# Two-layer HGRN and mLSTM backbone with adaptive modulation and mixture-of-experts

A Trainium2 kernel in Tile, and a series of changes to it. Each change is traced through the code, then its result is given.

Weights stream from DRAM in pieces. In the mixers' gemms `stage` loads them, `split` makes a float32r high part on ScalarE and a low part on VectorE, and TensorE accumulates three products per piece in PSUM banks of tag `mm`, which has three slots. Each mixer runs two groups `g` of four heads through `hgrn`, `silu_gate`, `mlstm_in`, `out_gate` and `mlstm`, keeps the gated results in `ya` and `yb`, and merges them after the loop. The second layer ends in a mixture of eight experts taken two at a time: `gather` selects token rows with one-hot matmuls, and the expert loop scatters results back through `selT` into `acc`. Data dependences order the engines, and tiles of one tag share a fixed number of slots, so when all of them are taken a new tile's first write waits until an earlier tile of that tag has had its last read.

## The inputs

The reference program's inputs, by name, type and shape:

~~~text
x_prompt: float32 [1, 128, 1024]
x_sample: float32 [1, 128, 1024]
c: float32 [1, 1024]
state_hgrn: float32 [1, 2, 2, 8, 128, 128]
state_mlstm_C: float32 [1, 2, 2, 8, 128, 128]
state_mlstm_n: float32 [1, 2, 2, 8, 128]
state_mlstm_m: float32 [1, 2, 2, 8]
c_ctx: float32 [1024]
w_ada: float32 [2, 1024, 6144]
b_ada: float32 [2, 6144]
w_in: float32 [2, 1024, 10272]
b_in: float32 [2, 10272]
hgrn_lb_raw: float32 [2, 2, 1024]
hgrn_norm_g: float32 [2, 128]
conv_w: float32 [2, 3, 3, 1024]
conv_b: float32 [2, 1024]
w_mq: float32 [2, 8, 128, 128]
w_mk: float32 [2, 8, 128, 128]
mlstm_fbias: float32 [2, 2, 8]
mlstm_norm_g: float32 [2, 128]
w_branch_a: float32 [2, 1024, 1024]
w_branch_b: float32 [2, 1024, 1024]
w_out: float32 [2, 1024, 1024]
ln1_g: float32 [2, 1024]
ln1_b: float32 [2, 1024]
ln2_g: float32 [2, 1024]
ln2_b: float32 [2, 1024]
ffn_w1: float32 [1, 1024, 2816]
ffn_w3: float32 [1, 1024, 2816]
ffn_w2: float32 [1, 2816, 1024]
moe_router_w: float32 [1, 1024, 8]
moe_router_b: float32 [1, 8]
moe_w1: float32 [1, 8, 1024, 2816]
moe_w3: float32 [1, 8, 1024, 2816]
moe_w2: float32 [1, 8, 2816, 1024]
~~~

## The kernel

This version passes the check below. Parts that the changes do not touch are left out, as marked.

~~~python
from contextlib import ExitStack
import concourse.bass as bass
import concourse.tile as tile
from concourse import mybir
from concourse._compat import with_exitstack
F32 = mybir.dt.float32
F32R = mybir.dt.float32r
I32 = mybir.dt.int32
AF = mybir.ActivationFunctionType
ALU = mybir.AluOpType
AX = mybir.AxisListType
PSUM = bass.MemoryType.PSUM
D = 1024
T = 128
NL = 2
H = 8
DH = 128
GW = 64
DFF = 2816
NE = 8
KT = D // 128
ALPHA = (2 * NL) ** 0.25
LN_EPS = 1e-5
HN_EPS = 1e-6
C_Q, C_FF, C_FB, C_I, C_G = 0, 1024, 2048, 3072, 4096
C_QK, C_V, C_O, C_GT, C_MA, C_MB = 5120, 6144, 7168, 8192, 8224, 9248
HC = 8
HO = HC * T
def cap(t, off, dims):
    a = t[:]
    return bass.AP(tensor=a.tensor, offset=a.offset + off,
                   ap=[list(a.ap[0])] + [list(d) for d in dims])
@with_exitstack
def backbone(ctx, tc, x_prompt, x_sample, c, state_hgrn, state_mlstm_C, state_mlstm_n, state_mlstm_m,
# ... lines 35 to 39 left out
    V, S, G, PE = nc.vector, nc.scalar, nc.gpsimd, nc.tensor
    act = S.activation
    def tt(out, a, b, op):
        V.tensor_tensor(out, a, b, op=op)
    def mm(out, lhsT, rhs, start=True, stop=True, pos=None):
        kw = {} if pos is None else {"tile_position": pos}
        PE.matmul(out, lhsT, rhs, start=start, stop=stop, skip_group_check=True, **kw)
    const = ctx.enter_context(tc.tile_pool(name="const", bufs=1))
    base = ctx.enter_context(tc.tile_pool(name="base", bufs=1))
    def rows_of(ap1d, n):
        return ap1d.rearrange("(r p) -> r p", p=128) if n is None else ap1d
    def bcast_row(ap1d, n):
        return bass.AP(tensor=ap1d.tensor, offset=ap1d.offset, ap=[[0, 128], [1, n]])
    ident = const.tile([128, 128], F32, name="ident")
# ... lines 54 to 56 left out
    ones = const.tile([128, 128], F32, name="ones")
    G.memset(ones, 1.0)
    xor = const.tile([128, 32], I32, name="xor")
    colx = const.tile([128, 32], I32, name="colx")
# ... lines 61 to 64 left out
    lmask = const.tile([128, 5, 32], I32, name="lmask")
    for l in range(5):
        V.tensor_scalar(lmask[:, l], xor, 1 << l, None, op0=ALU.is_ge)
    row8 = const.tile([8, 8, 128], F32R, name="row8")
    V.tensor_copy(row8, ident[0:8, 0:8, None].to_broadcast([8, 8, 128]))
    selc = const.tile([128, 2], F32, name="selc")
# ... lines 71 to 73 left out
    x = base.tile([128, 2, D], F32, name="x")
    def slot8(shape, name):
        return base.tile(shape, F32, tag="p8", name=name)
# ... lines 77 to 79 left out
    wp = dense.enter_context(tc.tile_pool(name="wp", bufs=1))
    ht = dense.enter_context(tc.tile_pool(name="ht", bufs=1))
    mmp = dense.enter_context(tc.tile_pool(name="mmp", bufs=1, space=PSUM))
    adp = dense.enter_context(tc.tile_pool(name="adp", bufs=1, space=PSUM))
    def bank(shape):
        return mmp.tile(shape, F32, tag="mm", name="mm", bufs=3)
    def rows_to_cols(pieces, name):
        n = sum(r for _, r in pieces)
        st = wp.tile([128, 128], F32, tag="rows", name="rows", bufs=1)
        at = 0
        for ap, r in pieces:
            nc.sync.dma_start(out=st[at:at + r, :], in_=ap)
            at += r
        ps = bank([128, 128])
        PE.transpose(ps[:, :n], st[:n, :], ident[:n, :n])
        out = const.tile([128, n], F32, name=name)
        S.copy(out, ps[:, :n])
        return out
    def r128(ap1d):
        return ap1d.rearrange("(r p) -> r p", p=128)
# ... lines 100 to 108 left out
    actT = const.tile([128, KT, 32], F32, name="actT")
    G.memset(actT, 0.0)
    csig = const.tile([128, 16], F32, name="csig")
# ... lines 112 to 115 left out
    lbm = const.tile([128, 2, 8], F32, name="lbm")
    lbe = const.tile([128, 2, 2, 8], F32, name="lbe")
    lb = const.tile([128, 2, 8], F32, name="lb")
    oml = const.tile([128, 2, 8], F32, name="oml")
# ... lines 120 to 130 left out
    def stage(src, r0, nk, c0, n):
        st = wp.tile([128, nk, n], F32, tag="ws", name="ws", bufs=3)
        nc.sync.dma_start(out=st, in_=src[r0:r0 + nk * 128, c0:c0 + n].rearrange("(k p) n -> p k n", p=128))
        return st
    def split(st, shape):
        hi = wp.tile(shape, F32R, tag="wh", name="wh", bufs=3)
        S.copy(hi, st)
        lo = wp.tile(shape, F32R, tag="wl", name="wl", bufs=3)
        tt(lo, st, hi.bitcast(F32), ALU.subtract)
        return hi, lo
    def load_w(src, r0, nk, c0, n):
        return split(stage(src, r0, nk, c0, n), [128, nk, n])
    KC = 2
    def gemm_fm(src, c0, n, rhs, r0=0, bank=bank):
        K = len(rhs)
        nj = (n + 127) // 128
        banks = [bank([128, 2, 256]) for _ in range((nj + 1) // 2)]
        for kq in range(0, K, KC):
            hi, lo = load_w(src, r0 + kq * 128, KC, c0, n)
            for j in range(nj):
                w = min(128, n - j * 128)
                o = banks[j // 2][0:w, j % 2, :]
                for k in range(KC):
                    rh, rl = rhs[kq + k]
                    first = kq + k == 0 and j % 2 == 0
                    wh, wl = hi[:, k, j * 128:j * 128 + w], lo[:, k, j * 128:j * 128 + w]
                    mm(o, wh, rh, first, False)
                    mm(o, wh, rl, False, False)
                    mm(o, wl, rh, False, kq + k == K - 1)
        chunk_done()
        return banks
    def gemm_tm(src, c0, n, rhs, r0=0):
        K = len(rhs)
# ... lines 164 to 176 left out
    def chunk_done():
        if todo:
            nxt = todo.pop(0)
            if nxt:
                ada(*nxt)
    mod = [const.tile([128, 48, 2], F32, name=f"mod{l}") for l in range(NL)]
    def ada(l, cc, pool=None):
        ps = adp.tile([128, 512], F32, tag="ad", name="ad")
        n = KT if pool else 2
        for kq in range(0, KT, n):
            st = (pool or wp).tile([128, n, 512], F32, tag="wa", name="wa", bufs=4 if pool else 2)
# ... lines 188 to 193 left out
        part = wp.tile([128, 512], F32, tag="part", name="part", bufs=1)
        S.copy(part, ps)
        pf = adp.tile([128, 4, 2], F32, tag="ad", name="adT")
# ... lines 197 to 200 left out
    def mod_gb(l, which, g, b):
        sh, sc = mod[l][:, 24 * which:24 * which + 8], mod[l][:, 24 * which + 8:24 * which + 16]
        gs = const.tile([128, 8, 2], F32, name=f"gs{l}{which}")
        bs = const.tile([128, 8, 2], F32, name=f"bs{l}{which}")
        V.tensor_scalar(gs, sc, 1.0, None, op0=ALU.add)
        if g is None:
            V.tensor_copy(bs, sh)
        else:
            tt(bs, gs, b[:, :, None].to_broadcast([128, 8, 2]), ALU.mult)
            tt(bs, bs, sh, ALU.add)
            tt(gs, gs, g[:, :, None].to_broadcast([128, 8, 2]), ALU.mult)
        return gs, bs
    def rsqrt(pool, src, n, mul, eps):
        v = pool.tile([128, n], F32, tag="rs_v", name="rs_v", bufs=2)
        y = pool.tile([128, n], F32, tag="rs_y", name="rs_y", bufs=2)
        t = pool.tile([128, n], F32, tag="rs_t", name="rs_t", bufs=2)
# ... lines 217 to 240 left out
    def act_split(pool, src, shape, tag, name, bufs=1):
        hi = pool.tile(shape, F32R, tag=tag + "h", name=name + "h", bufs=bufs)
        lo = pool.tile(shape, F32R, tag=tag + "l", name=name + "l", bufs=bufs)
        S.copy(hi, src)
        tt(lo, src, hi.bitcast(F32), ALU.subtract)
        return hi, lo
    def make_hT(pool, tag, src, gs, bs):
        hm = pool.tile([128, KT, 2, 128], F32, tag=tag, name="hm")
        modulate(src, gs, bs, hm)
        hi = ht.tile([128, KT, 256], F32R, tag="hTh", name="hTh", bufs=1)
        lo = ht.tile([128, KT, 256], F32R, tag="hTl", name="hTl", bufs=1)
        for q in range(2):
            s = slice(4 * q, 4 * q + 4)
            f = hm[:, s].rearrange("p k r t -> p k (r t)")
            S.copy(hi[:, s], f)
            tt(lo[:, s], f, hi[:, s].bitcast(F32), ALU.subtract)
        return hm, [(hi[:, k], lo[:, k]) for k in range(KT)]
    def gate_rows(pool, tag, l, at, bufs=1):
        gb = pool.tile([128, 2, D], F32, tag=tag, name="gb", bufs=bufs)
        for tr in range(2):
            for q4 in range(2):
                ps = bank([128, 4, 128])
                for k in range(4):
                    mm(ps[:, k], mod[l][:, at + q4 * 4 + k, tr:tr + 1].to_broadcast([128, 128]), ident)
                S.copy(gb[:, tr, q4 * 512:q4 * 512 + 512], ps.rearrange("p k t -> p (k t)"))
        return gb
    def layer_norm(small, pre):
        for tr in range(2):
            st = small.tile([128, 2, 6], F32, tag="ln_st", name="ln_st", bufs=2)
            mv = small.tile([128, 2], F32, tag="ln_mv", name="ln_mv", bufs=2)
            for q in range(2):
                V.bn_stats(st[:, q], pre[:, tr, q * 512:q * 512 + 512])
            V.bn_aggr(mv, st)
            rstd = rsqrt(small, mv[:, 1:2], 1, 1.0, LN_EPS)
            V.tensor_scalar(pre[:, tr], pre[:, tr], mv[:, 0:1], rstd, op0=ALU.subtract, op1=ALU.mult)
    def norm_rows(pool, tag, g, b, bufs=1):
        gb = pool.tile([128, 2, D], F32, tag=tag, name="ngb", bufs=bufs)
        nc.sync.dma_start(out=gb[:, 0], in_=bcast_row(g, D))
        nc.sync.dma_start(out=gb[:, 1], in_=bcast_row(b, D))
        return gb
    def affine(dst, src, gb):
        for tr in range(2):
            tt(dst[:, tr], src[:, tr], gb[:, 0], ALU.mult)
            tt(dst[:, tr], dst[:, tr], gb[:, 1], ALU.add)
    def mixer(l, src, gs, bs, mx, sm, hp, mp):
        _, rhs = make_hT(mx, "AQ", src, gs, bs)
        W = w_in[l]
        bi = v1[l]
        def bias_rows(c0):
            bt = mx.tile([128, 512], F32, tag="bb", name="bb", bufs=1)
            nc.sync.dma_start(out=bt, in_=bcast_row(b_in[l, c0:c0 + 512], 512))
            return bt
        grow = {}
        def gates():
            gh, gl = load_gate_w(W)
            pg = mp.tile([32, 256], F32, tag="mp", name="pg")
# ... lines 297 to 301 left out
            g32 = mx.tile([32, 256], F32, tag="acc", name="g32", bufs=2)
            S.copy(g32, pg)
            bg = sm.tile([8, 4], F32, name="bg")
            nc.sync.dma_start(out=bg, in_=b_in[l, C_GT:C_GT + 32].rearrange("(g h) -> h g", h=8))
            fb = sm.tile([8, 2], F32, name="fb")
            nc.sync.dma_start(out=fb, in_=mlstm_fbias[l].rearrange("d h -> h d"))
            m0 = sm.tile([8, 2], F32, name="m0")
            nc.sync.dma_start(out=m0, in_=state_mlstm_m[0, l].rearrange("d h -> h d"))
            m0c = sm.tile([128, 16], F32, name="m0c")
# ... lines 311 to 313 left out
            ig = mx.tile([8, 2, 2, 128], F32, tag="qk", name="ig", bufs=2)
            fg = mx.tile([8, 2, 2, 128], F32, tag="qk", name="fg", bufs=2)
            for w, dst in ((0, ig), (1, fg)):
                pw = mp.tile([8, 2, 256], F32, tag="mp", name="pw")
# ... lines 318 to 323 left out
            t1 = mx.tile([8, 2, 2, 128], F32, tag="w", name="t1", bufs=2)
            t2 = mx.tile([8, 2, 2, 128], F32, tag="w", name="t2", bufs=2)
# ... lines 326 to 330 left out
            Fc, M = t1, mx.tile([8, 2, 2, 128], F32, tag="kts", name="M", bufs=2)
# ... lines 332 to 342 left out
            EM = t2
            tt(EM, Fc, M, ALU.add)
            mT = sm.tile([8, 2], F32, name="mT")
# ... lines 346 to 351 left out
            Mh = sm.tile([8, 512], F32R, name="Mh")
            Ml = sm.tile([8, 512], F32R, name="Ml")
# ... lines 354 to 359 left out
            pc = mp.tile([128, 10, 8], F32, tag="mp", name="pc")
# ... lines 361 to 365 left out
            colsb = sm.tile([128, 10, 8], F32, name="colsb")
            V.tensor_copy(colsb, pc)
            n16 = mx.tile([16, 128], F32, tag="Co", name="n16", bufs=2)
            nc.sync.dma_start(out=n16, in_=state_mlstm_n[0, l].rearrange("d h k -> (d h) k"))
            pn0 = mp.tile([128, 2, 8], F32, tag="mp", name="pn0")
            PE.transpose(pn0.rearrange("p d h -> p (d h)"), n16, ident[0:16, 0:16])
            n0 = sm.tile([128, 2, 8], F32, name="n0")
            V.tensor_copy(n0, pn0)
            grow.update(n0=n0, Mh=Mh, Ml=Ml, col=colsb, m0c=m0c)
        def load_gate_w(W):
            st = mx.tile([128, KT, 32], F32, tag="acc", name="gws", bufs=2)
            nc.sync.dma_start(out=st, in_=W[:, C_GT:C_GT + 32].rearrange("(k p) n -> p k n", p=128))
            hi = mx.tile([128, KT, 32], F32R, tag="ca", name="gwh", bufs=2)
            lo = mx.tile([128, KT, 32], F32R, tag="ca", name="gwl", bufs=2)
            S.copy(hi, st)
            tt(lo, st, hi.bitcast(F32), ALU.subtract)
            return hi, lo
        ya, yb = [], []
        def hgrn(g):
            c5 = 512 * g
            h0 = 4 * g
            FF = slot8([128, 2, HC, T], "FF")
            KK = mx.tile([128, 2, HC, T], F32, tag="KK", name="KK")
            for dsrc, c0, fi, ki, v0 in ((0, C_FF, 1, 0, 8), (1, C_FB, 0, 1, 16)):
                banks = gemm_fm(W, c0 + c5, 512, rhs)
                for j in range(4):
# ... lines 392 to 397 left out
                    if l:
                        hh = h0 + j
                        V.tensor_scalar(fo, fo, oml[:, dsrc, hh:hh + 1], lb[:, dsrc, hh:hh + 1],
                                        op0=ALU.mult, op1=ALU.add)
                        V.tensor_scalar(ko, ko, oml[:, dsrc, hh:hh + 1], None, op0=ALU.mult)
            q = mx.tile([128, HC, T], F32, tag="q", name="q")
            banks = gemm_fm(W, C_Q + c5, 512, rhs)
            for j in range(4):
                V.tensor_scalar(q[:, 2 * j:2 * j + 2].rearrange("p r t -> p (r t)"), banks[j // 2][:, j % 2, :],
                                bi[:, h0 + j:h0 + j + 1], None, op0=ALU.add)
            Vv = mx.tile([128, 2, 4, T], F32, tag="Vv", name="Vv")
            bt = bias_rows(C_I + c5)
            banks = gemm_tm(W, C_I + c5, 512, rhs)
            for tr in range(2):
                tt(Vv[:, tr].rearrange("p h t -> p (h t)"), banks[tr], bt, ALU.add)
            S0 = mx.tile([128, 2, 4, T], F32, tag="S0", name="S0")
            for d in range(2):
                nc.sync.dma_start(out=S0[:, d], in_=state_hgrn[0, l, d, h0:h0 + 4].rearrange("h k v -> k h v"))
            AQ = mx.tile([128, 2, HC, T], F32, tag="AQ", name="AQ")
            tt(AQ, FF, q[:, None].to_broadcast([128, 2, HC, T]), ALU.mult)
            Dg = mx.tile([128, HC, 32], F32, tag="Dg", name="Dg")
            pl = hp.tile([128, HC, 32], F32, tag="hp", name="pl")
            for cc in range(HC):
                for b in range(4):
                    s = slice(32 * b, 32 * b + 32)
                    for d in range(2):
                        mm(pl[s, cc], KK[:, d, cc, s], q[:, cc, s], d == 0, d == 1, (0, 32 * b))
            S.copy(Dg, pl)
            def update(l2):
                m = 1 << l2
                nb = HC * 64 // m
                dims = [[2 * m, nb], [m + HO, 2], [1, m]]
                aap = cap(AQ, 0, dims)
                tt(aap, aap, cap(FF, m, [[2 * m, nb], [HO - m, 2], [0, m]]), ALU.mult)
                kap = cap(KK, 0, dims)
                tt(kap, kap, cap(FF, HO + m, [[2 * m, nb], [-HO - m, 2], [0, m]]), ALU.mult)
            def totals(l2):
                m = 1 << l2
                nb = 2 * HC * 64 // m
                lo = cap(FF, 0, [[2 * m, nb]])
                tt(lo, lo, cap(FF, m, [[2 * m, nb]]), ALU.mult)
            for l2 in range(5):
                m = 1 << l2
                Kc = mx.tile([128, HC, T], F32, tag="hA", name="Kc")
                nb = HC * 64 // m
                S.copy(cap(Kc, 0, [[2 * m, nb], [m, 2], [1, m]]), cap(KK, 0, [[2 * m, nb], [m + HO, 2], [1, m]]))
                pl = hp.tile([128, HC, 32], F32, tag="hp", name="pl")
                for cc in range(HC):
# ... lines 446 to 452 left out
            att = [hp.tile([128, 4, T], F32, tag="hp", name="att") for _ in range(2)]
            for cc in range(HC):
                for b in range(4):
                    s = slice(32 * b, 32 * b + 32)
                    w = slice(64 * (b // 2), 64 * (b // 2) + 64)
                    mm(att[cc // 4][s, cc % 4, w], KK[:, b & 1, cc, s], AQ[:, 1 - (b & 1), cc, w], pos=(0, 32 * b))
            update(5)
            totals(5)
            for cc in range(HC):
                a = att[cc // 4]
                mm(a[0:64, cc % 4, 64:128], KK[:, 0, cc, 0:64], AQ[:, 1, cc, 64:128], pos=(0, 0))
                mm(a[64:128, cc % 4, 0:64], KK[:, 1, cc, 64:128], AQ[:, 0, cc, 0:64], pos=(0, 64))
            at = mx.tile([128, HC, T], F32, tag="hB", name="at")
            for q4 in range(2):
                S.copy(at[:, 4 * q4:4 * q4 + 4], att[q4])
            for b in range(4):
                s = slice(32 * b, 32 * b + 32)
                V.tensor_copy(at[s, :, s], Dg[s])
            update(6)
            sq = mx.tile([128, HC, T], F32, tag="hA", name="sq")
            po = []
            for q4 in range(2):
                p = hp.tile([128, 4, T], F32, tag="hp", name="po")
                for i in range(4):
                    cc = 4 * q4 + i
                    hh, tr = cc // 2, cc % 2
                    mm(p[:, i], at[:, cc], Vv[:, tr, hh], True, tr == 0)
                    if tr:
                        mm(p[:, i], AQ[:, 1, cc], S0[:, 0, hh], False, False)
                        mm(p[:, i], AQ[:, 0, cc], S0[:, 1, hh], False, True)
                act(sq[:, 4 * q4:4 * q4 + 4], p, AF.Square)
                po.append(p)
            ss = sm.tile([128, HC], F32, tag="ss", name="ss", bufs=2)
            V.tensor_reduce(ss, sq, axis=AX.X, op=ALU.add)
            rstd = rsqrt(sm, ss, HC, 1.0 / DH, HN_EPS)
            y = mx.tile([128, HC, T], F32, tag="hB", name="y")
# ... lines 489 to 492 left out
            def states():
                for d in range(2):
                    pt = hp.tile([128, 4, T], F32, tag="hp", name="pt")
                    for hh in range(4):
                        PE.transpose(pt[:, hh], KK[:, d, 2 * hh], ident)
                    kt_ = mx.tile([128, 4, T], F32, tag="hA", name="kT")
                    S.copy(kt_, pt)
                    pst = hp.tile([128, 4, T], F32, tag="hp", name="pst")
                    for hh in range(4):
                        mm(pst[:, hh], kt_[:, hh], Vv[:, 0, hh])
                    so = mx.tile([128, 4, T], F32, tag="hB", name="sT")
                    S.copy(so, pst)
                    nc.sync.dma_start(out=new_hgrn[0, l, d, h0:h0 + 4].rearrange("h k v -> k h v"), in_=so)
            return y, states
        def silu_gate(g):
            gsl = mx.tile([128, HC, T], F32, tag="gsl", name="gsl", bufs=2)
            banks = gemm_fm(W, C_G + 512 * g, 512, rhs)
            for j in range(4):
                ps = banks[j // 2][:, j % 2, :]
                b = bi[:, 32 + 4 * g + j:33 + 4 * g + j]
                o = gsl[:, 2 * j:2 * j + 2].rearrange("p r t -> p (r t)")
                act(o, ps, AF.Sigmoid, bias=b)
                V.scalar_tensor_tensor(o, ps, b, o, op0=ALU.add, op1=ALU.mult)
            return gsl
        def gate_out(pp, y, norm, gate):
            for q4 in range(2):
                s = slice(4 * q4, 4 * q4 + 4)
                ps = pp.tile([128, 4, T], F32, tag=pp.name, name="yT")
                for i in range(4):
                    PE.transpose(ps[:, i], y[:, 4 * q4 + i], ident)
                V.scalar_tensor_tensor(gate[:, s], ps, norm, gate[:, s], op0=ALU.mult, op1=ALU.mult)
            return gate
        def y_split(y):
            hi = mx.tile([128, HC, T], F32R, tag="yh", name="yh", bufs=2)
            lo = mx.tile([128, HC, T], F32R, tag="yl", name="yl", bufs=2)
            S.copy(hi, y)
            tt(lo, y, hi.bitcast(F32), ALU.subtract)
            return [(hi[:, 2 * h:2 * h + 2].rearrange("p r t -> p (r t)"),
                     lo[:, 2 * h:2 * h + 2].rearrange("p r t -> p (r t)")) for h in range(4)]
        ncol = sm.tile([128, 2, 8], F32, name="ncol")
        def mlstm_in(g):
            c5 = 512 * g
            h0 = 4 * g
            raw = mx.tile([128, 4, 2, T], F32, tag="raw", name="raw")
            banks = gemm_fm(W, C_QK + c5, 512, rhs)
            for j in range(4):
                act(raw[:, j].rearrange("p r t -> p (r t)"), banks[j // 2][:, j % 2, :], AF.Identity,
                    bias=bi[:, 40 + h0 + j:41 + h0 + j])
            V1 = mx.tile([128, 2, 4, 132], F32, tag="V1", name="V1")
            G.memset(V1[:, :, :, 128:129], 1.0)
            bt = bias_rows(C_V + c5)
            banks = gemm_tm(W, C_V + c5, 512, rhs)
            for tr in range(2):
                tt(V1[:, tr, :, 0:128], banks[tr].rearrange("p (h t) -> p h t", h=4),
                   bt.rearrange("p (h t) -> p h t", h=4), ALU.add)
            return raw, V1
        def out_gate(g):
            so = mx.tile([128, HC, T], F32, tag="so", name="so", bufs=2)
            banks = gemm_fm(W, C_O + 512 * g, 512, rhs)
            for j in range(4):
                act(so[:, 2 * j:2 * j + 2].rearrange("p r t -> p (r t)"), banks[j // 2][:, j % 2, :], AF.Sigmoid,
                    bias=bi[:, 56 + 4 * g + j:57 + 4 * g + j])
            return so
        def mlstm(g, raw, V1):
            h0 = 4 * g
            cw = v2[l]
            hb = mx.tile([128, 4, 2, T], F32, tag="hb", name="hb")
            wm4 = mx.tile([128, 2, 4, T], F32, tag="wm", name="wm")
            nc.sync.dma_start(out=wm4[:, 0], in_=w_mq[l, h0:h0 + 4].rearrange("h d e -> d h e"))
            nc.sync.dma_start(out=wm4[:, 1], in_=w_mk[l, h0:h0 + 4].rearrange("h d e -> d h e"))
            C4 = mx.tile([128, 2, 4, 132], F32, tag="C1", name="C1")
            for d in range(2):
                nc.sync.dma_start(out=C4[:, d, :, 0:128], in_=state_mlstm_C[0, l, d, h0:h0 + 4].rearrange("h k v -> k h v"))
            V.tensor_copy(C4[:, :, :, 128], grow["n0"][:, :, h0:h0 + 4])
            col, m0c = grow["col"], grow["m0c"]
            for j in range(4):
                hh = h0 + j
                def tap(i, jj):
                    return cw[:, (3 * i + jj) * 8 + hh:(3 * i + jj) * 8 + hh + 1]
                r = raw[:, j]
                r4 = r.rearrange("p r (w c) -> p (r w) c", c=GW)
                acc = mx.tile([128, 2, T], F32, tag="acc", name="acc", bufs=2)
                a4 = acc.rearrange("p r (w c) -> p (r w) c", c=GW)
                V.tensor_scalar(acc, r, tap(1, 1), cw[:, 72 + hh:73 + hh], op0=ALU.mult, op1=ALU.add)
                def add(o, i, w):
                    V.scalar_tensor_tensor(o, i, w, o, op0=ALU.mult, op1=ALU.add)
# ... lines 579 to 587 left out
                ca = mx.tile([128, 2, T], F32, tag="ca", name="ca", bufs=2)
# ... lines 589 to 591 left out
                pqk = mp.tile([128, 2, 2, T], F32, tag="mp", name="pqk")
# ... lines 593 to 595 left out
                qk = mx.tile([128, 2, 2, T], F32, tag="qk", name="qk", bufs=2)
                S.copy(qk[:, 0], pqk[:, 0])
                S.mul(qk[:, 1], pqk[:, 1], DH ** -0.5)
                pb = mp.tile([128, 2, 2, T], F32, tag="mp", name="pb")
                pbf = pb.rearrange("p d r t -> p (d r t)")
                mm(pbf, row8[:, hh], grow["Mh"], True, False)
                mm(pbf, row8[:, hh], grow["Ml"], False, True)
                w_ = mx.tile([128, 2, 2, T], F32, tag="w", name="w", bufs=2)
                for d in range(2):
                    for tr in range(2):
                        V.tensor_scalar(w_[:, d, tr], pb[:, d, tr], col[:, 2 * d + tr, hh:hh + 1], 0.0,
                                        op0=ALU.add, op1=ALU.min)
                qa = mx.tile([128, 2, T], F32, tag="qa", name="qa")
                for d in range(2):
                    act(qa[:, d], pb[:, d, 1], AF.Exp, bias=m0c[:, 8 * d + hh:8 * d + hh + 1])
                act(w_, w_, AF.Exp)
                G.affine_select(out=w_[:, 0], in_=w_[:, 0], pattern=[[0, 2], [1, T]], compare_op=ALU.is_ge,
                                fill=0.0, base=0, channel_multiplier=-1)
                G.affine_select(out=w_[:, 1], in_=w_[:, 1], pattern=[[0, 2], [-1, T]], compare_op=ALU.is_ge,
                                fill=0.0, base=0, channel_multiplier=1)
                tt(qa, qa, qk[:, 0, 1][:, None].to_broadcast([128, 2, T]), ALU.mult)
                pS = mp.tile([128, 2, T], F32, tag="mp", name="pS")
                for tr in range(2):
# ... lines 619 to 621 left out
                for tr in range(2):
                    pn = mp.tile([128, 2, 132], F32, tag="mp", name="pn")
                    for d in range(2):
                        mm(pn[:, d, 0:129], w_[:, d, tr], V1[:, tr, j, 0:129], True, tr == 0)
                        if tr:
                            mm(pn[:, d, 0:129], qa[:, d], C1[:, d, 0:129], False, True)
                    rr = sm.tile([128, 2], F32, tag="rr", name="rr", bufs=2)
                    em = cap(col, (4 + tr) * 8 + hh, [[16, 2]])
                    tt(rr, pn[:, :, 128], em, ALU.max)
                    V.scalar_tensor_tensor(rr, pn[:, :, 128], -1.0, rr, op0=ALU.mult, op1=ALU.max)
# ... lines 632 to 635 left out
                pk = mp.tile([128, T], F32, tag="mp", name="pk")
                mm(pk, ca[:, 0], wm[:, 1])
                kts = mx.tile([128, 2, T], F32, tag="kts", name="kts", bufs=2)
                for d in range(2):
                    V.tensor_scalar(kts[:, d], pk, col[:, 8 + d, hh:hh + 1], DH ** -0.5, op0=ALU.mult, op1=ALU.mult)
                pC = mp.tile([128, 2, 132], F32, tag="mp", name="pC")
                for d in range(2):
                    mm(pC[:, d, 0:129], kts[:, d], V1[:, 0, j, 0:129])
                Co = mx.tile([128, 2, T], F32, tag="Co", name="Co", bufs=2)
                S.copy(Co, pC[:, :, 0:128])
                V.tensor_copy(ncol[:, :, hh], pC[:, :, 128])
                nc.sync.dma_start(out=new_C[0, l, :, hh].rearrange("d k v -> k d v"), in_=Co)
            if dbg:
                dbg(f"hb{l}{g}", hb)
            st = sm.tile([128, HC, 6], F32, tag="gst", name="gst", bufs=1)
            mv = sm.tile([128, HC, 2], F32, tag="gmv", name="gmv", bufs=1)
# ... lines 652 to 660 left out
        for g in range(2):
            y, states = hgrn(g)
            gsl = silu_gate(g)
            ya += y_split(gate_out(hp, y, pcol[:, 48 + l:49 + l], gsl))
            states()
            if g == 0:
                gates()
            raw, V1 = mlstm_in(g)
            so = out_gate(g)
            hbf = mlstm(g, raw, V1)
            yb.append(gate_out(mp, hbf, pcol[:, 50 + l:51 + l], so))
        pn_ = mp.tile([16, 128], F32, tag="mp", name="pn_")
        PE.transpose(pn_, ncol.rearrange("p d h -> p (d h)"), ident)
        nrow = sm.tile([16, 128], F32, name="nrow")
        V.tensor_copy(nrow, pn_)
        nc.sync.dma_start(out=new_n[0, l].rearrange("d h k -> (d h) k"), in_=nrow)
        sg = []
        for c0, v0, tag in ((C_MA, 64, "FF"), (C_MB, 72, "KK")):
            t_ = slot8([128, 8, 256], "sg") if tag == "FF" else mx.tile([128, 8, 256], F32, tag=tag, name="sg")
# ... lines 680 to 685 left out
        mg = mx.tile([128, 8, 256], F32, tag="AQ", name="mg")
        mgh = ht.tile([128, 8, 256], F32R, tag="hTh", name="mgh")
        mgl = ht.tile([128, 8, 256], F32R, tag="hTl", name="mgl")
# ... lines 689 to 694 left out
        for q4 in range(2):
            banks = gemm_fm(w_branch_b[l], 512 * q4, 512, ybs)
            for i in range(2):
                s = slice(4 * q4 + 2 * i, 4 * q4 + 2 * i + 2)
                tt(sg[1][:, s], banks[i], sg[1][:, s], ALU.mult)
                tt(mg[:, s], mg[:, s], sg[1][:, s], ALU.add)
                S.copy(mgh[:, s], mg[:, s])
                tt(mgl[:, s], mg[:, s], mgh[:, s].bitcast(F32), ALU.subtract)
        if dbg:
            dbg(f"merged{l}", mg)
        return [(mgh[:, k], mgl[:, k]) for k in range(8)]
    def residual(z, gb, q4, tr, ps):
        s = slice(512 * q4, 512 * q4 + 512)
        tt(z[:, tr, s], ps, gb[:, tr, s], ALU.mult)
        V.scalar_tensor_tensor(z[:, tr, s], x[:, tr, s], ALPHA, z[:, tr, s], op0=ALU.mult, op1=ALU.add)
    nbias = []
    for l in range(NL):
        nb_ = const.tile([128, 16], F32, name=f"nb{l}")
        V.tensor_scalar(nb_, v1[l][:, 8:24], -1.0, None, op0=ALU.mult)
        nbias.append(nb_)
    def mixer_half(l, src, gs, bs):
        with ExitStack() as es:
            mx = es.enter_context(tc.tile_pool(name=f"mx{l}", bufs=1))
            sm = es.enter_context(tc.tile_pool(name=f"sm{l}", bufs=1))
            hp = es.enter_context(tc.tile_pool(name=f"hp{l}", bufs=2, space=PSUM))
            mp = es.enter_context(tc.tile_pool(name=f"mp{l}", bufs=2, space=PSUM))
            return mixer(l, src, gs, bs, mx, sm, PoolTag(hp, "hp"), PoolTag(mp, "mp"))
    def mix_out(l, mrhs, pool, small, tags, bufs=1):
        z = slot8([128, 2, D], "z")
        gb = gate_rows(pool, tags[0], l, 16, bufs)
        ng = norm_rows(pool, tags[1], ln1_g[l], ln1_b[l], bufs)
        for q4 in range(2):
            banks = gemm_tm(w_out[l], 512 * q4, 512, mrhs)
            for tr in range(2):
                residual(z, gb, q4, tr, banks[tr])
        layer_norm(small, z)
        return z, ng
    class PoolTag:
        def __init__(self, pool, name):
            self.pool, self.name = pool, name
        def tile(self, shape, dt, tag, name):
            return self.pool.tile(shape, dt, tag=self.name, name=name)
    with tc.tile_pool(name="first", bufs=1) as first:
# ... lines 738 to 744 left out
    with ExitStack() as es:
        fx = es.enter_context(tc.tile_pool(name="fx", bufs=1))
        fp = es.enter_context(tc.tile_pool(name="fp", bufs=1, space=PSUM))
# ... lines 748 to 754 left out
        gTh = fx.tile([128, 22, 256], F32R, name="gTh")
        gTl = fx.tile([128, 22, 256], F32R, name="gTl")
        def fbank(shape):
            return fp.tile(shape, F32, tag="fp", name="fp", bufs=4)
        for f0 in range(0, DFF, 512):
            n = min(512, DFF - f0)
            ts = []
            for b in gemm_fm(ffn_w1[0], f0, n, rhs, bank=fbank):
                t_ = fx.tile([128, 2, 256], F32, tag="gt", name="gt", bufs=4)
# ... lines 764 to 797 left out
    ms = dense.enter_context(tc.tile_pool(name="ms", bufs=1))
    z, ng = mix_out(1, mrhs, ms, ms, ("e8", "e8"), 2)
    gs, bs = mod_gb(1, 1, v2[1][:, 80:88], v2[1][:, 88:96])
    hm = ms.tile([128, KT, 2, 128], F32, tag="big", name="hm2")
# ... lines 802 to 805 left out
    pe = dense.enter_context(tc.tile_pool(name="pe", bufs=1, space=PSUM))
    def gbank(shape):
        return pe.tile(shape, F32, tag="g", name="g", bufs=2)
    wr = ms.tile([128, KT, NE], F32, name="wr")
    nc.sync.dma_start(out=wr, in_=moe_router_w[0].rearrange("(k p) e -> p k e", p=128))
    br = ms.tile([128, NE], F32, name="br")
    nc.sync.dma_start(out=br, in_=bcast_row(moe_router_b[0], NE))
    tri = ms.tile([128, NE, NE], F32, name="tri")
    G.memset(tri, 1.0)
    G.affine_select(out=tri, in_=tri, pattern=[[1, NE], [-1, NE]], compare_op=ALU.is_ge, fill=0.0,
                    base=-1, channel_multiplier=0)
    upper = ms.tile([128, 128], F32, name="upper")
    G.affine_select(out=upper, in_=ones, pattern=[[1, 128]], compare_op=ALU.is_ge, fill=0.0,
                    base=-1, channel_multiplier=-1)
    slot_i = ms.tile([128, 128], I32, name="slot_i")
    G.iota(slot_i, pattern=[[1, 128]], base=0, channel_multiplier=0)
    slots = ms.tile([128, 128], F32, name="slots")
    V.tensor_copy(slots, slot_i)
    pl = gbank([128, 2, NE])
    for tr in range(2):
        for kt in range(KT):
            mm(pl[:, tr], hm[:, kt, tr], wr[:, kt], kt == 0, kt == KT - 1)
    S2 = [128, 2, NE]
    S3 = [128, 2, NE, NE]
    pr = ms.tile(S2, F32, name="pr")
    r1 = ms.tile([128, 2], F32, name="r1")
    gt = ms.tile(S3, F32, name="gt")
    eq = ms.tile(S3, F32, name="eq")
    mask = ms.tile(S2, F32, name="mask")
    comb = ms.tile(S2, F32, name="comb")
    pos = ms.tile(S2, F32, name="pos")
# ... lines 837 to 854 left out
    tt(comb, comb, r1[:, :, None].to_broadcast(S2), ALU.mult)
    pp = gbank([128, 3, NE])
    mm(pp[:, 0], upper, mask[:, 0])
    mm(pp[:, 1], upper, mask[:, 1], True, False)
# ... lines 859 to 862 left out
    most = ms.tile([128, 1], F32, name="most")
    V.tensor_reduce(most, pp[:, 2], axis=AX.X, op=ALU.max)
    most_i = ms.tile([128, 1], I32, name="most_i")
    V.tensor_copy(most_i, most)
    hh = ht.tile([128, 2, D], F32R, tag="hTh", name="hhh")
    hl = ht.tile([128, 2, D], F32R, tag="hTl", name="hhl")
    for tr in range(2):
        for q4 in range(2):
            ps = gbank([128, 4, 128])
            for k in range(4):
                PE.transpose(ps[:, k], hm[:, 4 * q4 + k, tr], ident)
            s = slice(512 * q4, 512 * q4 + 512)
            psf = ps.rearrange("p k t -> p (k t)")
            S.copy(hh[:, tr, s], psf)
            tt(hl[:, tr, s], psf, hh[:, tr, s].bitcast(F32), ALU.subtract)
    acc = ms.tile([128, 2, D], F32, tag="big", name="acc")
    G.memset(acc, 0.0)
    def mload(src, r0, c0, n):
        st = ms.tile([128, 4, n], F32, tag="mws", name="mws", bufs=3)
        nc.sync.dma_start(out=st, in_=src[r0:r0 + 512, c0:c0 + n].rearrange("(k p) n -> p k n", p=128))
        out = []
        for i in range(2):
            s2 = st[:, 2 * i:2 * i + 2]
            hi = ms.tile([128, 2, n], F32R, tag="mwh", name="mwh", bufs=4)
            S.copy(hi, s2)
            lo = ms.tile([128, 2, n], F32R, tag="mwl", name="mwl", bufs=4)
            tt(lo, s2, hi.bitcast(F32), ALU.subtract)
            out += [(hi[:, k], lo[:, k]) for k in range(2)]
        return out
    def experts(first_slot):
        sl = slots
        if first_slot:
            sl = ms.tile([128, 128], F32, name="slots2")
            V.tensor_scalar(sl, slots, float(first_slot), None, op0=ALU.add)
        def gather(p2):
            sel = ms.tile([128, 2, 2, 128], F32R, tag="sel", name="sel", bufs=1)
            for tr in range(2):
                for i in range(2):
                    e = 2 * p2 + i
                    V.tensor_scalar(sel[:, tr, i], sl, pos[:, tr, e:e + 1], mask[:, tr, e:e + 1],
                                    op0=ALU.is_equal, op1=ALU.mult)
            ps = gbank([128, 2, 2, 128])
            for tr in range(2):
                for i in range(2):
                    PE.transpose(ps[:, i, tr], sel[:, tr, i].bitcast(F32), ident)
            selT = ms.tile([128, 2, 2, 128], F32R, tag="selT", name="selT", bufs=2)
            S.copy(selT, ps)
            xh = ms.tile([128, KT, 256], F32R, tag="e8", name="xh", bufs=2)
            xl = ms.tile([128, KT, 256], F32R, tag="e8", name="xl", bufs=2)
            rhs = [sel[:, tr].rearrange("p i t -> p (i t)") for tr in range(2)]
            for k2 in range(0, KT, 2):
                ps = gbank([128, 2, 256])
                for k in range(2):
                    s = slice(128 * (k2 + k), 128 * (k2 + k) + 128)
                    for tr in range(2):
                        mm(ps[:, k], hh[:, tr, s], rhs[tr], tr == 0, False)
                        mm(ps[:, k], hl[:, tr, s], rhs[tr], False, tr == 1)
                o = slice(k2, k2 + 2)
                S.copy(xh[:, o], ps)
                tt(xl[:, o], ps, xh[:, o].bitcast(F32), ALU.subtract)
            return selT, xh, xl
        nxt = gather(0)
        for p2 in range(NE // 2):
            selT, xh, xl = nxt
            for i in range(2):
                e = 2 * p2 + i
                s = slice(128 * i, 128 * i + 128)
                gT = []
                for f0 in range(0, DFF, 512):
                    n = min(512, DFF - f0)
                    b13 = []
                    for src in (moe_w1, moe_w3):
                        b = bank([128, n])
                        for kq in range(0, KT, 4):
                            for k, (wh, wl) in enumerate(mload(src[0, e], kq * 128, f0, n)):
                                kt = kq + k
                                mm(b, xh[:, kt, s], wh, kt == 0, False)
                                mm(b, xl[:, kt, s], wh, False, False)
                                mm(b, xh[:, kt, s], wl, False, kt == KT - 1)
                        b13.append(b)
                    t_ = wp.tile([128, n], F32, tag="wa", name="gt_", bufs=2)
# ... lines 944 to 946 left out
                    for j in range(n // 128):
                        PE.transpose(ps[:, j], t_[:, j * 128:j * 128 + 128], ident)
                    gh = ms.tile([128, n // 128, 128], F32R, tag="gh", name="gh", bufs=6)
                    gl = ms.tile([128, n // 128, 128], F32R, tag="gl", name="gl", bufs=6)
                    S.copy(gh, ps)
                    tt(gl, ps, gh.bitcast(F32), ALU.subtract)
                    gT += [(gh[:, j], gl[:, j]) for j in range(n // 128)]
                if i and p2 + 1 < NE // 2:
                    nxt = gather(p2 + 1)
                yb = [pe.tile([128, 512], F32, tag="y", name="ye", bufs=2) for _ in range(2)]
# ... lines 957 to 964 left out
                for q4 in range(2):
                    o = slice(512 * q4, 512 * q4 + 512)
                    yh = ms.tile([128, 512], F32R, tag="yh", name="yh", bufs=1)
                    yl = ms.tile([128, 512], F32R, tag="yl", name="yl", bufs=1)
                    S.copy(yh, yb[q4])
                    tt(yl, yb[q4], yh.bitcast(F32), ALU.subtract)
                    for tr in range(2):
                        ps = gbank([128, 512])
                        mm(ps, selT[:, i, tr], yh, True, False)
                        mm(ps, selT[:, i, tr], yl, False, True)
                        V.scalar_tensor_tensor(acc[:, tr, o], ps, comb[:, tr, e:e + 1], acc[:, tr, o],
                                               op0=ALU.mult, op1=ALU.add)
# ... lines 977 to 987 left out
    affine(x, z, ng)
    nc.sync.dma_start(out=y_prompt[0], in_=x[:, 0])
    nc.sync.dma_start(out=y_sample[0], in_=x[:, 1])
    dense.close()
_INS = ['x_prompt', 'x_sample', 'c', 'state_hgrn', 'state_mlstm_C', 'state_mlstm_n', 'state_mlstm_m', 'c_ctx',
# ... lines 993 to 995 left out
_OUTS = [((1, 128, 1024), 'float32'), ((1, 128, 1024), 'float32'), ((1, 2, 2, 8, 128, 128), 'float32'),
         ((1, 2, 2, 8, 128, 128), 'float32'), ((1, 2, 2, 8, 128), 'float32'), ((1, 2, 2, 8), 'float32')]
def kernel(**inputs):
# ... lines 999 to 1005 left out
    for name in _INS:
        a = _np.ascontiguousarray(inputs[name])
        arrays[f"in_{name}_dram"] = a
        args.append(nc.dram_tensor(f"in_{name}_dram", a.shape, _mybir.dt.from_np(a.dtype), kind="ExternalInput").ap())
    for i, (shape, dtype) in enumerate(_OUTS):
        dt = _mybir.dt.from_np(_np.dtype(dtype))
        args.append(nc.dram_tensor(f"out_{i}_dram", shape, dt, kind="ExternalOutput").ap())
# ... lines 1013 to 1017 left out
~~~

## The check

Each version is built for the chip and then run in the instruction-level simulator with its race detector on. The run must end, and the outputs must be finite and agree with the reference within bounds. A version can fail by a data race (a PSUM bank conflict among them), a semaphore race, a deadlock, NaN or inf, wrong values, a read of memory that it has not written, or a refusal by the build. The simulator fills memory that was never written with NaN and refuses most reads of bytes that still belong to an earlier tile. Tile gives a tile its slot at its first write; tiles of one tag take their slots in the order in which the code first writes them, while other ready work may be reordered; a deadlock over slots is found when the kernel is built.

## Change 1, to the kernel above

~~~diff
--- before.py
+++ after.py
@@ -547,7 +547,7 @@
                    bt.rearrange("p (h t) -> p h t", h=4), ALU.add)
             return raw, V1
         def out_gate(g):
-            so = mx.tile([128, HC, T], F32, tag="so", name="so", bufs=2)
+            so = mx.tile([128, HC, T], F32, tag="so", name="so")
             banks = gemm_fm(W, C_O + 512 * g, 512, rhs)
             for j in range(4):
                 act(so[:, 2 * j:2 * j + 2].rearrange("p r t -> p (r t)"), banks[j // 2][:, j % 2, :], AF.Sigmoid,
@@ -605,7 +605,7 @@
                     for tr in range(2):
                         V.tensor_scalar(w_[:, d, tr], pb[:, d, tr], col[:, 2 * d + tr, hh:hh + 1], 0.0,
                                         op0=ALU.add, op1=ALU.min)
-                qa = mx.tile([128, 2, T], F32, tag="qa", name="qa")
+                qa = mx.tile([128, 2, T], F32, tag="qa", name="qa", bufs=2)
                 for d in range(2):
                     act(qa[:, d], pb[:, d, 1], AF.Exp, bias=m0c[:, 8 * d + hh:8 * d + hh + 1])
                 act(w_, w_, AF.Exp)
@@ -894,7 +894,7 @@
         if first_slot:
             sl = ms.tile([128, 128], F32, name="slots2")
             V.tensor_scalar(sl, slots, float(first_slot), None, op0=ALU.add)
-        def gather(p2):
+        for p2 in range(NE // 2):
             sel = ms.tile([128, 2, 2, 128], F32R, tag="sel", name="sel", bufs=1)
             for tr in range(2):
                 for i in range(2):
@@ -905,7 +905,7 @@
             for tr in range(2):
                 for i in range(2):
                     PE.transpose(ps[:, i, tr], sel[:, tr, i].bitcast(F32), ident)
-            selT = ms.tile([128, 2, 2, 128], F32R, tag="selT", name="selT", bufs=2)
+            selT = ms.tile([128, 2, 2, 128], F32R, tag="selT", name="selT", bufs=1)
             S.copy(selT, ps)
             xh = ms.tile([128, KT, 256], F32R, tag="e8", name="xh", bufs=2)
             xl = ms.tile([128, KT, 256], F32R, tag="e8", name="xl", bufs=2)
@@ -920,10 +920,6 @@
                 o = slice(k2, k2 + 2)
                 S.copy(xh[:, o], ps)
                 tt(xl[:, o], ps, xh[:, o].bitcast(F32), ALU.subtract)
-            return selT, xh, xl
-        nxt = gather(0)
-        for p2 in range(NE // 2):
-            selT, xh, xl = nxt
             for i in range(2):
                 e = 2 * p2 + i
                 s = slice(128 * i, 128 * i + 128)
@@ -951,8 +947,6 @@
                     S.copy(gh, ps)
                     tt(gl, ps, gh.bitcast(F32), ALU.subtract)
                     gT += [(gh[:, j], gl[:, j]) for j in range(n // 128)]
-                if i and p2 + 1 < NE // 2:
-                    nxt = gather(p2 + 1)
                 yb = [pe.tile([128, 512], F32, tag="y", name="ye", bufs=2) for _ in range(2)]
                 for kt in range(22):
                     hi, lo = load_w(moe_w2[0, e], kt * 128, 1, 0, D)
~~~

The change gives the so tile of out_gate one slot and qa two, moves the body of gather to the top of each p2 pass, and gives selT one slot. Two things are to be checked: whether the g = 0 so tile, kept in yb, has its last read before out_gate(1) first writes its own, and whether every read of selT precedes the next pass's S.copy(selT, ps).

`out_gate(0)` fills `so`, `gate_out` scales it in place and `yb.append(...)` keeps it. No line of the `g` loop reads `yb` back. Its data reaches TensorE as the pairs `ybs` in `gemm_fm(w_branch_b[l], 512 * q4, 512, ybs)`, after the loop, and such pairs are what `y_split` makes. With one slot, the first `act` of `out_gate(1)` must wait for that split to read the old `so`.

Meanwhile the two `banks` of `out_gate(1)` hold two of the three `mm` slots, and only the waiting `act` empties them. A further 512-column gemm needs two banks, gets one and cannot finish. `mm` tiles are first written in code order, so the matmuls after the loop that read `ya` queue behind it. `ya` holds two `y_split` results, which fill both `yh` slots. The split of `yb[0]` therefore finds no `yh` slot, `so` is never released, and the circle closes.

For `selT`, every `mm(ps, selT[:, i, tr], ...)` stands before the next pass's `S.copy(selT, ps)`, so one slot serves it.

Verdict: it deadlocks.

Result: the version deadlocked.

~~~text
DeadlockException: Deadlock detected!
Tile yh_4778 (needed by I-4780, InstTensorCopy from kernel.py::528) is waiting for a slot of tag 'yh' (without tag= or offset=, a tile's tag is its name) of pool 'mx0' (bufs=2); all of that tag's slots are held by yh_1345, yh_3248.
Tile so_3514 (needed by I-3662, InstActivation from kernel.py::553) is waiting for a slot of tag 'so' (without tag= or offset=, a tile's tag is its name) of pool 'mx0' (bufs=1); all of that tag's slots are held by so_1714.
Tile wh_4116 (needed by I-4117, InstTensorCopy from kernel.py::137) is waiting for a slot of tag 'wh' (without tag= or offset=, a tile's tag is its name) of pool 'wp' (bufs=3); all of that tag's slots are held by wh_4026, wh_4056, wh_4086.
[cut]
~~~

## Change 2, to the kernel above

~~~diff
--- before.py
+++ after.py
@@ -894,7 +894,7 @@
         if first_slot:
             sl = ms.tile([128, 128], F32, name="slots2")
             V.tensor_scalar(sl, slots, float(first_slot), None, op0=ALU.add)
-        def gather(p2):
+        for p2 in range(NE // 2):
             sel = ms.tile([128, 2, 2, 128], F32R, tag="sel", name="sel", bufs=1)
             for tr in range(2):
                 for i in range(2):
@@ -920,10 +920,6 @@
                 o = slice(k2, k2 + 2)
                 S.copy(xh[:, o], ps)
                 tt(xl[:, o], ps, xh[:, o].bitcast(F32), ALU.subtract)
-            return selT, xh, xl
-        nxt = gather(0)
-        for p2 in range(NE // 2):
-            selT, xh, xl = nxt
             for i in range(2):
                 e = 2 * p2 + i
                 s = slice(128 * i, 128 * i + 128)
@@ -951,8 +947,6 @@
                     S.copy(gh, ps)
                     tt(gl, ps, gh.bitcast(F32), ALU.subtract)
                     gT += [(gh[:, j], gl[:, j]) for j in range(n // 128)]
-                if i and p2 + 1 < NE // 2:
-                    nxt = gather(p2 + 1)
                 yb = [pe.tile([128, 512], F32, tag="y", name="ye", bufs=2) for _ in range(2)]
                 for kt in range(22):
                     hi, lo = load_w(moe_w2[0, e], kt * 128, 1, 0, D)
~~~

The change removes the function gather and runs its body at the top of each p2 pass, instead of one pass ahead inside the expert loop. Two things are to be checked: whether all reads of xh and xl in one pass precede their next first writes in the two e8 slots, and whether selT, xh and xl hold the current p2's values wherever the expert loop reads them.

Each pass first writes `xh` in `S.copy(xh[:, o], ps)` and `xl` in the `tt` after it, which fills both `e8` slots. Their later reads are the three `mm` per `kt` into `b`, in the `f0` loops of `i` = 0 and `i` = 1. All of them stand ahead of the next pass's copy, so no earlier pass's `e8` tile has a read left after that line. While that copy waits, its `ps` may hold one of the two `g` slots. Tag `g` is first written in code order, so every `gbank` tile of the finishing pass has had its slot by then, and the awaited matmuls write `mm` banks.

`sel[:, tr, i]` is built from `pos` and `mask` at `e = 2 * p2 + i` in the same pass. `rhs` flattens `i` and `t`, so columns `128 * i` onward of `xh` and `xl` belong to that expert, and `s` reads exactly those. `selT[:, i, tr]` is the transpose of the same `sel[:, tr, i]`. The inlined lines overwrite `e` and `s`, but the `i` loop sets both again first. Four passes cover eight experts.

Verdict: it passes the check.

Result: the version passed the check.

## Change 3, on top of change 2

~~~diff
--- before.py
+++ after.py
@@ -905,7 +905,7 @@
             for tr in range(2):
                 for i in range(2):
                     PE.transpose(ps[:, i, tr], sel[:, tr, i].bitcast(F32), ident)
-            selT = ms.tile([128, 2, 2, 128], F32R, tag="selT", name="selT", bufs=2)
+            selT = ms.tile([128, 2, 2, 128], F32R, tag="selT", name="selT", bufs=1)
             S.copy(selT, ps)
             xh = ms.tile([128, KT, 256], F32R, tag="e8", name="xh", bufs=2)
             xl = ms.tile([128, KT, 256], F32R, tag="e8", name="xl", bufs=2)
~~~

The change lowers the slots of the tag selT from two to one. Two things are to be checked: whether the last matmul that reads selT[:, i, tr] in one p2 pass comes before the next pass's S.copy(selT, ps) in the code, and whether the gbank tile that feeds that copy can hold its slot while the copy waits without keeping those matmuls from theirs.

`selT` is written by one `S.copy(selT, ps)` at the top of a pass. It is read by `mm(ps, selT[:, i, tr], yh, True, False)` and the `yl` matmul after it, in the `q4` and `tr` loops of `i` = 0 and `i` = 1. The last of these reads closes the pass, and the next copy stands in the following pass. When that copy asks for a slot, the `selT` that holds it has no read placed later in the code, so one slot is enough.

The copy's source is a `gbank` tile, and tag `g` has two slots. `i` = 1 writes four `gbank` tiles in the scatter, two `q4` by two `tr`, and all four precede the next pass's transposes. Tiles of a tag are first written in code order, so each of the four has had its slot before that source takes one. Their matmuls need only `selT`, `yh` and `yl`, all written from this pass's data, and `V.scalar_tensor_tensor` into `acc` drains them. The waiting source holds one `g` slot that no unfinished reader of `selT` needs.

Verdict: it passes the check.

Result: the version passed the check.

## Change 4, on top of change 3

~~~diff
--- before.py
+++ after.py
@@ -490,20 +490,19 @@
                 tt(y[:, 4 * q4:4 * q4 + 4], po[q4], rstd[:, 4 * q4:4 * q4 + 4, None].to_broadcast([128, 4, T]), ALU.mult)
             if dbg:
                 dbg(f"ya{l}{g}", y)
-            def states():
-                for d in range(2):
-                    pt = hp.tile([128, 4, T], F32, tag="hp", name="pt")
-                    for hh in range(4):
-                        PE.transpose(pt[:, hh], KK[:, d, 2 * hh], ident)
-                    kt_ = mx.tile([128, 4, T], F32, tag="hA", name="kT")
-                    S.copy(kt_, pt)
-                    pst = hp.tile([128, 4, T], F32, tag="hp", name="pst")
-                    for hh in range(4):
-                        mm(pst[:, hh], kt_[:, hh], Vv[:, 0, hh])
-                    so = mx.tile([128, 4, T], F32, tag="hB", name="sT")
-                    S.copy(so, pst)
-                    nc.sync.dma_start(out=new_hgrn[0, l, d, h0:h0 + 4].rearrange("h k v -> k h v"), in_=so)
-            return y, states
+            for d in range(2):
+                pt = hp.tile([128, 4, T], F32, tag="hp", name="pt")
+                for hh in range(4):
+                    PE.transpose(pt[:, hh], KK[:, d, 2 * hh], ident)
+                kt_ = mx.tile([128, 4, T], F32, tag="hA", name="kT")
+                S.copy(kt_, pt)
+                pst = hp.tile([128, 4, T], F32, tag="hp", name="pst")
+                for hh in range(4):
+                    mm(pst[:, hh], kt_[:, hh], Vv[:, 0, hh])
+                so = mx.tile([128, 4, T], F32, tag="hB", name="sT")
+                S.copy(so, pst)
+                nc.sync.dma_start(out=new_hgrn[0, l, d, h0:h0 + 4].rearrange("h k v -> k h v"), in_=so)
+            return y
         def silu_gate(g):
             gsl = mx.tile([128, HC, T], F32, tag="gsl", name="gsl", bufs=2)
             banks = gemm_fm(W, C_G + 512 * g, 512, rhs)
@@ -659,10 +658,9 @@
                                 op0=ALU.subtract, op1=ALU.mult)
             return hbf
         for g in range(2):
-            y, states = hgrn(g)
+            y = hgrn(g)
             gsl = silu_gate(g)
             ya += y_split(gate_out(hp, y, pcol[:, 48 + l:49 + l], gsl))
-            states()
             if g == 0:
                 gates()
             raw, V1 = mlstm_in(g)
~~~

The change removes the function states and runs its body at the end of hgrn, ahead of silu_gate and gate_out. Two things are to be checked: whether sT can take the single hB slot without waiting on a read of y that the code places after it, and whether gate_out's yT can get one of the two hp slots after pt and pst have used them.

`y` is a tile of tag `hB` in `mx`, whose pool has one buffer, and `sT` is of the same tag. `y` is still to be read by `PE.transpose(ps[:, i], y[:, 4 * q4 + i], ident)` in `gate_out`, which the code now places after `S.copy(so, pst)`. The `sT` of `d` = 0 therefore gets its slot only once those eight transposes have run.

The transposes write `yT`, taken from `hp` with two slots. Before it in code order come `pt` and `pst` for `d` = 0 and `d` = 1. Each `pt` is emptied by `S.copy(kt_, pt)`, and the single `hA` slot of `kT` turns over once the `pst` matmuls have read it. Both `pst` tiles thus get filled and take the two `hp` slots, and each is released only by its `S.copy(so, pst)`.

The circle is closed. The first copy waits for `hB`, held by `y`; `y` waits for the transposes; `yT` waits for an `hp` slot; both slots are held by `pst` tiles whose copies wait for `sT`. Ready work elsewhere cannot free any of the three.

Verdict: it deadlocks.

Result: the version deadlocked.

~~~text
DeadlockException: Deadlock detected!
Tile sT_1214 (needed by I-1215, InstTensorCopy from kernel.py::503) is waiting for a slot of tag 'hB' of pool 'mx0' (bufs=1); all of that tag's slots are held by y_1199.
Tile yT_1363 (needed by I-1364, InstMatmult from kernel.py::521) is waiting for a slot of tag 'hp' of pool 'hp0' (bufs=2); all of that tag's slots are held by pst_1209, pst_1224.
Tile sg_4021 (needed by I-4144, InstActivation from kernel.py::681) is waiting for a slot of tag 'p8' of pool 'base' (bufs=1); all of that tag's slots are held by FF_2216.
Tile wh_4242 (needed by I-4243, InstTensorCopy from kernel.py::137) is waiting for a slot of tag 'wh' (without tag= or offset=, a tile's tag is its name) of pool 'wp' (bufs=3); all of that tag's slots are held by wh_4152, wh_4182, wh_4212.
[cut]
~~~

## Change 5, to the kernel above

~~~diff
--- before.py
+++ after.py
@@ -951,8 +951,6 @@
                     S.copy(gh, ps)
                     tt(gl, ps, gh.bitcast(F32), ALU.subtract)
                     gT += [(gh[:, j], gl[:, j]) for j in range(n // 128)]
-                if i and p2 + 1 < NE // 2:
-                    nxt = gather(p2 + 1)
                 yb = [pe.tile([128, 512], F32, tag="y", name="ye", bufs=2) for _ in range(2)]
                 for kt in range(22):
                     hi, lo = load_w(moe_w2[0, e], kt * 128, 1, 0, D)
~~~

The change removes the call gather(p2 + 1) from the expert loop, leaving nxt = gather(0) as the only call in experts. Two things are to be checked: whether selT, xh and xl unpacked from nxt hold the rows selected for experts 2 * p2 and 2 * p2 + 1 in every pass, and whether those tiles keep their selT and e8 slots until the last pass has read them.

`nxt = gather(0)` stands ahead of the `p2` loop, and each pass starts with `selT, xh, xl = nxt`. With the inner call gone no line in the loop rebinds `nxt`, so all four passes unpack the same three tiles. Inside `gather(0)`, `e = 2 * p2 + i` is 0 and 1, so `sel` is built from columns 0 and 1 of `pos` and `mask`. `xh` and `xl` hold those two experts' token rows, and `selT` maps results back to those tokens.

For `p2` = 1, 2 and 3 the loop loads `moe_w1`, `moe_w3` and `moe_w2` of experts 2 to 7 and scales by `comb[:, tr, e:e + 1]`, but multiplies the rows of experts 0 and 1 and scatters to their tokens. Six of the eight contributions to `acc` are computed from the rows selected for experts 0 and 1 and sent to those tokens, whichever tokens chose the expert at hand.

The slots are no obstacle. One `selT` tile takes one of that tag's two slots, and `xh` and `xl` fill the two `e8` slots with no later `gather` in the loop asking for them. The run ends, and `y_prompt` and `y_sample` carry wrong expert sums.

Verdict: it gives wrong values.

Result: the version gave wrong values.

~~~text
output 0 (1, 128, 1024): relative error 7.096e-01 (under 2e-2 is asked for); farthest at (0, 126, 519): 0.37230342626571655 for 11.088114738464355
output 1 (1, 128, 1024): relative error 7.223e-01 (under 2e-2 is asked for); farthest at (0, 110, 628): 0.9223961234092712 for 8.546335220336914
output 2 (1, 2, 2, 8, 128, 128): relative error 1.295e-06 (under 2e-2 is asked for); farthest at (0, 1, 0, 1, 57, 32): 0.3835853636264801 for 0.3835941255092621
output 3 (1, 2, 2, 8, 128, 128): relative error 3.408e-06 (under 2e-2 is asked for); farthest at (0, 1, 1, 4, 121, 96): -1.3830198049545288 for -1.383016586303711
output 4 (1, 2, 2, 8, 128): relative error 2.490e-06 (under 2e-2 is asked for); farthest at (0, 1, 1, 4, 121): -0.9444350004196167 for -0.9444324970245361
[cut]
~~~
